# Partition sums for RMSNorm and LayerNorm moved to split float32r matmuls, with buffers laid over existing ones

A Trainium2 kernel in raw Bass, reviewed for correctness before it was run.

## The reference

~~~python
import jax, jax.numpy as jnp
from jax import lax
import numpy as np
D_MODEL = 2048
BATCH = 1
SEQ = 256
DEPTH = 1
N_META = 16
D_MIX = D_MODEL
D_SC = D_MIX // 2
D_CF = D_MIX - D_SC
SC_WIDTH = 3
CF_WIDTH = 31
D_IN = 3 * D_SC + 2 * D_CF
D_FF = 5632
FFN_RES_SCALE = 0.5
EPS = 1e-6
kernel_name = "hymba_parallel_shortconv_conformer_macaron"
def rmsnorm(x, g):
    xf = x.astype(jnp.float32)
    y = xf * lax.rsqrt(jnp.mean(xf * xf, axis=-1, keepdims=True) + EPS)
    return (y * g.astype(jnp.float32)).astype(x.dtype)
def layernorm(x, g, b):
    xf = x.astype(jnp.float32)
    mu = jnp.mean(xf, axis=-1, keepdims=True)
    var = jnp.mean(jnp.square(xf - mu), axis=-1, keepdims=True)
    y = (xf - mu) * lax.rsqrt(var + EPS)
    return (y * g.astype(jnp.float32) + b.astype(jnp.float32)).astype(x.dtype)
def causal_dwconv(x, w):
    k, c = w.shape
    return lax.conv_general_dilated(
        x, w.astype(x.dtype)[:, None, :], window_strides=(1,), padding=[(k - 1, 0)],
        dimension_numbers=("NWC", "WIO", "NWC"), feature_group_count=c)
def swiglu(h, w_gate, w_up, w_down):
    return (jax.nn.silu(h @ w_gate) * (h @ w_up)) @ w_down
def setup_inputs(seed: int = 0) -> dict:
    key = jax.random.key(seed)
    ks = jax.random.split(key, 24)
    f32 = jnp.float32
    nrm = lambda k, shape, scale: (jax.random.normal(k, shape, f32) * scale).astype(f32)
    gain = lambda k, shape: 1.0 + 0.05 * jax.random.normal(k, shape, f32)
    L = DEPTH
    return {
        "x": jax.random.normal(ks[0], (BATCH, SEQ, D_MODEL), f32),
        "meta_tokens": nrm(ks[1], (N_META, D_MODEL), 1.0),
        "ffn1_norm": gain(ks[2], (L, D_MODEL)),
        "ffn1_w_gate": nrm(ks[3], (L, D_MODEL, D_FF), D_MODEL ** -0.5),
        "ffn1_w_up": nrm(ks[4], (L, D_MODEL, D_FF), D_MODEL ** -0.5),
        "ffn1_w_down": nrm(ks[5], (L, D_FF, D_MODEL), D_FF ** -0.5),
        "mix_norm": gain(ks[6], (L, D_MODEL)),
        "w_in": nrm(ks[7], (L, D_MODEL, D_IN), D_MODEL ** -0.5),
        "b_in": nrm(ks[8], (L, D_IN), 0.02),
        "conv_sc_w": nrm(ks[9], (L, SC_WIDTH, D_SC), SC_WIDTH ** -0.5),
        "conv_cf_w": nrm(ks[10], (L, CF_WIDTH, D_CF), CF_WIDTH ** -0.5),
        "conv_cf_b": nrm(ks[11], (L, D_CF), 0.02),
        "ln_cf_g": gain(ks[12], (L, D_CF)),
        "ln_cf_b": nrm(ks[13], (L, D_CF), 0.02),
        "w_out": nrm(ks[14], (L, D_MIX, D_MODEL), D_MIX ** -0.5),
        "ffn2_norm": gain(ks[15], (L, D_MODEL)),
        "ffn2_w_gate": nrm(ks[16], (L, D_MODEL, D_FF), D_MODEL ** -0.5),
        "ffn2_w_up": nrm(ks[17], (L, D_MODEL, D_FF), D_MODEL ** -0.5),
        "ffn2_w_down": nrm(ks[18], (L, D_FF, D_MODEL), D_FF ** -0.5),
        "final_norm": gain(ks[19], (D_MODEL,)),
    }
def token_mixing(h, w_in, b_in, conv_sc_w, conv_cf_w, conv_cf_b, ln_cf_g, ln_cf_b, w_out):
    u = h @ w_in + b_in.astype(h.dtype)
    b_sc = u[..., :D_SC]
    c_sc = u[..., D_SC:2 * D_SC]
    v_sc = u[..., 2 * D_SC:3 * D_SC]
    a_cf = u[..., 3 * D_SC:3 * D_SC + D_CF]
    g_cf = u[..., 3 * D_SC + D_CF:]
    y_sc = b_sc * causal_dwconv(c_sc * v_sc, conv_sc_w)
    z = a_cf * jax.nn.sigmoid(g_cf)
    z = causal_dwconv(z, conv_cf_w) + conv_cf_b.astype(z.dtype)
    y_cf = jax.nn.silu(layernorm(z, ln_cf_g, ln_cf_b))
    return jnp.concatenate([y_sc, y_cf], axis=-1) @ w_out
def reference(x, meta_tokens, ffn1_norm, ffn1_w_gate, ffn1_w_up, ffn1_w_down, mix_norm, w_in, b_in,
              conv_sc_w, conv_cf_w, conv_cf_b, ln_cf_g, ln_cf_b, w_out,
              ffn2_norm, ffn2_w_gate, ffn2_w_up, ffn2_w_down, final_norm):
    bsz = x.shape[0]
    meta = jnp.broadcast_to(meta_tokens.astype(x.dtype)[None], (bsz, N_META, x.shape[-1]))
    hs = jnp.concatenate([meta, x], axis=1)
    for l in range(DEPTH):
        hs = hs + FFN_RES_SCALE * swiglu(rmsnorm(hs, ffn1_norm[l]), ffn1_w_gate[l], ffn1_w_up[l], ffn1_w_down[l])
        hs = hs + token_mixing(rmsnorm(hs, mix_norm[l]), w_in[l], b_in[l], conv_sc_w[l], conv_cf_w[l],
                               conv_cf_b[l], ln_cf_g[l], ln_cf_b[l], w_out[l])
        hs = hs + FFN_RES_SCALE * swiglu(rmsnorm(hs, ffn2_norm[l]), ffn2_w_gate[l], ffn2_w_up[l], ffn2_w_down[l])
    out = rmsnorm(hs, final_norm)
    return out[:, N_META:]
_drawn_inputs = setup_inputs
def setup_inputs(seed=0):
    import zlib
    import numpy as np
    out = dict(_drawn_inputs(seed))
    spreads = {}
    factors = {'b_in': 2.828, 'conv_cf_b': 4.561, 'ln_cf_g': 2.959, 'ln_cf_b': 8.0, 'ffn2_norm': 3.503}
    for name, (base, spread) in spreads.items():
        noise = np.random.default_rng([zlib.crc32(name.encode()), seed]).standard_normal(out[name].shape)
        drawn = base * np.exp(spread * noise) if base else spread * noise
        out[name] = __import__('jax').numpy.asarray(drawn.astype(out[name].dtype))
    for name, factor in factors.items():
        out[name] = (out[name] * factor).astype(out[name].dtype)
    return out
~~~

## The kernel before

This version passed the check below.

Parts that the change does not touch are left out, as marked.

~~~python
from contextlib import ExitStack
import concourse.bass as bass
from concourse import mybir
ALU = mybir.AluOpType
ACT = mybir.ActivationFunctionType
F32 = mybir.dt.float32
F32R = mybir.dt.float32r
P = 128
EPS = 1e-6
BLOCK = 1024
RING = 4
BANK = 512
SET = 4
def build(nc, x, meta_tokens, ffn1_norm, ffn1_w_gate, ffn1_w_up, ffn1_w_down, mix_norm, w_in, b_in,
          conv_sc_w, conv_cf_w, conv_cf_b, ln_cf_g, ln_cf_b, w_out,
          ffn2_norm, ffn2_w_gate, ffn2_w_up, ffn2_w_down, final_norm, out):
    D = x.shape[2]
    SEQ = x.shape[1]
    META = meta_tokens.shape[0]
    T = META + SEQ
    FF = ffn1_w_gate.shape[2]
    KD = D // P
    KF = FF // P
    DS = conv_sc_w.shape[2]
    KS = DS // P
    SCW = conv_sc_w.shape[1]
    CFW = conv_cf_w.shape[1]
    PAD = CFW - 1 - META
    HALVES = SEQ // P
    ALL = slice(0, T)
    KEPT = slice(META, T)
    G_FF = KF // 2
    G_D = KD // SET
    G_MIX = KS // 2
    G_B = KS // SET
    N_GU = 2 * KD // 4
    N_DOWN = KF // 2
    N_B = KD // 2
    N_OUT = KS // 2
    sizes = [("gu1", G_FF, N_GU), ("down1", G_D, N_DOWN), ("ag", G_MIX, N_GU), ("cv", G_MIX, N_GU),
             ("b", G_B, N_B), ("out_sc", G_D, N_OUT), ("out_cf", G_D, N_OUT),
             ("gu2", G_FF, N_GU), ("down2", G_D, N_DOWN)]
    block0, group0, n_groups, n_blocks = {}, {}, {}, {}
# ... lines 44 to 50 left out
    with ExitStack() as ctx:
        def sb(name, shape, dt=F32):
            return ctx.enter_context(nc.sbuf_tensor(name, shape, dt))
        def sem(name):
            return ctx.enter_context(nc.semaphore(name))
        ps = ctx.enter_context(nc.psum_tensor("ps", [P, 2 * SET, BANK], F32))
        ROW_BLOCK, BUFFER = T, 4 * T
        sb("to_rows", [P, (192 - nc.sbuf_base) % 256 // 32 * 8])
        x_at = nc.sbuf_base
        sb("x_region", [P, 2 * KD * T])
        a_at = nc.sbuf_base
        sb("a_region", [P, 2 * KF * T])
        gain1 = sb("gain1", [P, KD])
        raw = [sb(f"raw{i}", [P, BLOCK]) for i in range(RING)]
        w_at = nc.sbuf_base
        sb("w_region", [P, 2 * RING * BUFFER])
        assert w_at % 256 == 0 and x_at % 256 == a_at % 256 == 192 and 4 * BUFFER % 256 == 0
        sq = sb("sq", [P, 2, T])
        step = sb("step", [P, 2, T])
        sq_sum = step[:, 0, :]
        rstd = sb("rstd", [P, T])
        tok = sb("tok", [P, 4, HALVES])
        tok_sums = sb("tok_sums", [P, HALVES, G_D])
        t12 = sb("t12", [P, 4, T])
        t1, t2 = t12[:, 0:2, :], t12[:, 2:4, :]
        res = sb("res", [P, KD, T])
        par = sb("par", [P, 4, P])
        ident = sb("ident", [P, P])
        ones = sb("ones", [P, P])
        x_sums, meta_sum = tok[:, 0:3, :].rearrange("p s h -> p h s"), tok[:, 3, 0:1]
        def at(name, offset, shape, dt=F32):
            return nc.alloc_sbuf_tensor_at(name, shape, dt, offset=offset)
        x_hi = at("x_hi", x_at, [P, KD, T], F32R)
        x_lo = at("x_lo", x_at + 4 * KD * T, [P, KD, T], F32R)
        x2_hi = at("x2_hi", x_at + 0, [P, KD, SEQ], F32R)
        x2_lo = at("x2_lo", x_at + 0 + 4 * KD * SEQ, [P, KD, SEQ], F32R)
        def weights(name, rows, pitch, shift):
            n = BLOCK // rows
            lead = shift(0) % 32 // 4
            both = [[at(f"{name}_{part}{s}", w_at + 4 * (BUFFER * (RING * b + s) - lead) + shift(s),
                        [P, rows, pitch], F32R)[:, :, lead:lead + n] for s in range(RING)]
                    for b, part in enumerate(("hi", "lo"))]
            assert all(shift(s) + 4 * ((rows - 1) * pitch + n) <= 4 * BUFFER for s in range(RING))
            return both
        NEAR = SEQ + -(-(SCW - 1) // 4) * 4
        w_rows = weights("w_rows", 4, ROW_BLOCK, lambda s: 0)
        w_class = [weights(f"w_class{q}_", 4, 256, lambda s: 256 // 4 * q) for q in range(4)]
        w_same = [weights(f"w_same{q}_", 2, BANK, lambda s: 256 // 4 * q) for q in range(4)]
# ... lines 99 to 109 left out
        def block_weights(phase, g, i):
            s = slot(phase, g, i)
            if phase in ("gu1", "ag"):
                both = w_rows if isinstance(g, int) and g == 0 else w_class[i // 2]
            elif phase == "down1":
                a, b = down_rows[i]
                both = w_same[a % 4] if b == a + 4 else w_next[a % 4]
# ... lines 117 to 146 left out
        ln_rstd = at("ln_rstd", ln_at + 2 * tile_bytes, [P, SEQ])
        zd = at("zd", ln_at + 3 * tile_bytes, [P, 2, SEQ])
        PRODUCTS = 6
        tap_product = at("tap_product", ln_at + 5 * tile_bytes, [P, PRODUCTS, 2, SEQ])
        assert ln_at + (5 + 2 * PRODUCTS) * tile_bytes <= a_at + 4 * 2 * KF * T
        rows0 = [("mix", mix_norm[0], KD), ("ffn2", ffn2_norm[0], KD),
                 ("cf_b", conv_cf_b[0], KS), ("ln_g", ln_cf_g[0], KS),
                 ("ln_b", ln_cf_b[0], KS)]
        row0, used = {}, 0
        for name, _, n in rows0:
            row0[name] = used
            used += n
        row0["sc_w"] = used
        n_rows = [used + SCW * KS, b_in.shape[1] // P, P, CFW * KS - P]
        def param(name, i):
            if name == "ffn1":
                return gain1[:, i:i + 1]
            return par[:, 0, row0[name] + i:row0[name] + i + 1]
        def bias_in(i):
            return par[:, 1, i:i + 1]
        def cf_tap(k, c):
            row = k * KS + c
            return par[:, 2 + row // P, row % P:row % P + 1]
        raw_loaded = [sem(f"raw_loaded{i}") for i in range(RING)]
        hi_ready = sem("hi_ready")
        lo_ready = sem("lo_ready")
        block_used = sem("block_used")
        emptied = sem("emptied")
        gain_loaded, gain_turned, gain_ready = sem("gain_loaded"), sem("gain_turned"), sem("gain_ready")
        par_loaded, x_loaded = sem("par_loaded"), [sem(f"x_loaded{i}") for i in range(4)]
        meta_loaded, meta_turned, meta_ready = sem("meta_loaded"), sem("meta_turned"), sem("meta_ready")
        first_hi, first_lo, x_squared = sem("first_hi"), sem("first_lo"), sem("x_squared")
        first_loaded = [sem("first_loaded0"), sem("first_loaded1")]
        ones_set, ident_zero, ident_set = sem("ones_set"), sem("ident_zero"), sem("ident_set")
        par_turned, par_ready, x_turned = sem("par_turned"), sem("par_ready"), sem("x_turned")
        gain_of = {"start": "ffn1", "down1": "mix", "out_cf": "ffn2"}
        xhi_ready, xlo_ready, sq_ready, sum_ready, stats_done, var_ready, sd_ready, newton = (
            {n: sem(f"{what}_{n}") for n in gain_of}
            for what in ("xhi_ready", "xlo_ready", "sq_ready", "sum_ready", "stats_done", "var_ready",
                         "sd_ready", "newton"))
        silu_ready, prod_ready, ahi_ready, alo_ready = (
            {n: sem(f"{what}_{n}") for n in ("gu1", "gu2")}
            for what in ("silu_ready", "prod_ready", "ahi_ready", "alo_ready"))
        pad_set, sig_ready, z_ready = sem("pad_set"), sem("sig_ready"), sem("z_ready")
        c_ready, cv_ready, sc_step = sem("c_ready"), sem("cv_ready"), sem("sc_step")
        cf_step, ln_added = sem("cf_step"), sem("ln_added")
        cf_first, cf_second, cf_product = sem("cf_first"), sem("cf_second"), sem("cf_product")
        sc_first = sem("sc_first")
        gain_spread, tile_done = sem("gain_spread"), sem("tile_done")
        sums_set, tok_read = sem("sums_set"), sem("tok_read")
        last_var_sum, last_var = sem("last_var_sum"), sem("last_var")
        last_sd = sem("last_sd")
        last_newton = [sem(f"last_newton{h}") for h in range(HALVES)]
        ysc_ready, ysc_hi, ysc_lo = sem("ysc_ready"), sem("ysc_hi"), sem("ysc_lo")
        ln_mean_done, ln_mu_set, centred = sem("ln_mean_done"), sem("ln_mu_set"), sem("centred")
        ln_sq, ln_var_sum, ln_var_done = sem("ln_sq"), sem("ln_var_sum"), sem("ln_var_done")
        ln_folded, gain_halved = sem("ln_folded"), sem("gain_halved")
        ln_var, ln_sd, ln_newton, normed = sem("ln_var"), sem("ln_sd"), sem("ln_newton"), sem("normed")
        ycf_ready, ycf_hi, ycf_lo = sem("ycf_ready"), sem("ycf_hi"), sem("ycf_lo")
        o_scaled, o_scaled_s, stored = sem("o_scaled"), sem("o_scaled_s"), sem("stored")
# ... lines 207 to 209 left out
        def before_block(phase, g, i):
            return block0[phase] + i + n_blocks[phase] * g
        def slot(phase, g, i):
            return (n_blocks[phase] * g + i) % RING if isinstance(g, int) else i % RING
        def turn(phase, g, i):
            if isinstance(g, int):
# ... lines 216 to 246 left out
        width = {"gu1": T, "down1": T, "ag": T, "cv": NEAR, "b": SEQ, "out_sc": SEQ, "out_cf": SEQ,
                 "gu2": SEQ, "down2": SEQ}
        def tokens(phase):
            return slice(T - width[phase], T)
        STEPS = CFW - 1
# ... lines 252 to 267 left out
        HALF_BLOCK = slice(0, 2), slice(2, 4)
# ... lines 269 to 360 left out
        def _(pe):
# ... lines 362 to 372 left out
            def start_between(i):
# ... lines 374 to 376 left out
                if i == 5:
                    pe.wait_ge(par_loaded, 16 * (len(rows0) + 4))
                    pe.wait_ge(emptied, KD)
                    for s in range(4):
                        pe.transpose(ps[:, 4, s * P:s * P + n_rows[s]], par_rows[0:n_rows[s], s, :],
                                     ident[0:n_rows[s], 0:n_rows[s]]).then_inc(par_turned, 1)
            pe.wait_ge(ones_set, 1)
            def keep_warm(n):
                for _ in range(n):
                    pe.matmul(ps[:, 0, 0:P], ones[:, :], ones[:, :], start=True, stop=True)
            keep_warm(7)
            pe.wait_ge(ident_set, 1)
            pe.wait_ge(gain_loaded, 16)
            pe.transpose(ps[:, 3, 0:KD], gain_rows[:, :], ident[0:KD, 0:KD]).then_inc(gain_turned, 1)
            keep_warm(3)
            turn_pair(0)
            pe.wait_ge(meta_loaded, 16 * HALVES)
            for h in range(HALVES):
                m = pe.transpose(ps[:, 7, h * P:(h + 1) * P], m_rows[:, h, :], ident[:, :])
            m.then_inc(meta_turned, 1)
            turn_pair(1)
            keep_warm(4)
            def product(bank, n, w_high, w_low, act_high, act_low, first, last):
                dst = ps[:, bank, 0:n]
                pe.matmul(dst, w_high, act_high, start=first, stop=False)
                pe.matmul(dst, w_high, act_low, start=False, stop=False)
                return pe.matmul(dst, w_low, act_high, start=False, stop=last)
            def start_group(phase, g):
                if phase != "gu1" or not isinstance(g, int) or g > 0:
                    pe.wait_ge(emptied, banks_before(phase, g) - SET)
            def start_block(phase, g, i):
                pe.wait_ge(lo_ready, before_block(phase, g, i) + 1)
            def square_sums(norm, phase):
                pe.wait_ge(sum_ready[norm], 5 if norm == "start" else KD)
                pe.matmul(ps[:, 7, 0:width[phase]], ones[:, :], sq_sum[:, tokens(phase)],
                          start=True, stop=True).then_inc(stats_done[norm], 1)
                pe.wait_ge(stats_done[norm], 1)
            def paired(phase, norm):
                toks = tokens(phase)
                def body(g, parity):
                    first_group = isinstance(g, int) and g == 0
                    start_group(phase, g)
                    if norm and isinstance(g, int) and g == 1:
                        pe.wait_ge(var_ready[norm], 1)
                        if norm == "start":
                            pe.wait_ge(par_ready, 4)
                    for i in range(n_blocks[phase]):
                        s = slot(phase, g, i)
                        opening = norm == "start" and first_group
                        if opening and i == 0:
                            pe.wait_ge(first_lo, 1)
# ... lines 428 to 430 left out
                        for j, c in ([(j, c) for j in range(2) for c in range(4)] if phase in ("cv", "gu2")
# ... lines 432 to 435 left out
                                if opening and i == 0 and c == 2 and j == 0:
                                    start_block(phase, g, i)
                                cols = slice(j * P, (j + 1) * P)
                                bank = SET * parity + 2 * (i % 2) + j
                                moving = ((x2_hi[:, k, :], x2_lo[:, k, :]) if phase == "gu2"
                                          else (x_hi[:, k, toks], x_lo[:, k, toks]))
                                m = product(bank, width[phase], w_hi[:, c, cols], w_lo[:, c, cols],
                                            *moving, k == 0, k == KD - 1)
                        m.then_inc(block_used, 1)
                        if norm and first_group and i == (6 if norm == "start" else 3):
# ... lines 446 to 482 left out
            def last_group(g):
# ... lines 484 to 500 left out
                for i in range(split):
# ... lines 502 to 507 left out
                    if i == N_DOWN // 2 and g < G_D - 1:
                        if g == 0:
                            pe.wait_ge(emptied, banks_before("down2", 0))
                        for h in range(HALVES):
                            for j in range(SET):
                                m = pe.transpose(ps[:, HALVES * (g + 1) + h, j * P:(j + 1) * P],
                                                 res[:, SET * g + j, META + h * P:META + (h + 1) * P], ident[:, :])
                            m.then_inc(res_turned, 1)
                    if i == N_DOWN // 2 and g == G_D - 1:
                        pe.wait_ge(ident_doubled, 1)
                        for h in range(HALVES):
                            for j in range(SET):
                                pe.matmul(ps[:, HALVES * g + h, j * P:(j + 1) * P],
                                          res[:, SET * g + j, META + h * P:META + (h + 1) * P], ident[:, :],
                                          start=False, stop=False)
                if split < N_DOWN:
                    for h in range(HALVES):
                        for i in range(split, N_DOWN):
                            if h == 0:
                                start_block("down2", g, i)
                            m = half_block(i, h)
                        m.then_inc(tile_done, 1)
            def layernorm_sums(b):
                if b == 6:
                    pe.wait_ge(ln_added, KS)
                    pe.wait_ge(emptied, banks_before("out_sc", 1))
                    pe.matmul(ps[:, 0, SEQ:2 * SEQ], ones[:, :], ln_sum[:, :],
                              start=True, stop=True).then_inc(ln_mean_done, 1)
                    pe.wait_ge(ln_mean_done, 1)
                if b == 10:
                    pe.wait_ge(ln_var_sum, 1)
                    pe.wait_ge(emptied, banks_before("out_sc", 2))
                    pe.matmul(ps[:, SET, SEQ:2 * SEQ], ones[:, :], ln_sum[:, :],
                              start=True, stop=True).then_inc(ln_var_done, 1)
                    pe.wait_ge(ln_var_done, 1)
                if b == 7:
                    pe.wait_ge(ln_mu_set, 1)
                if b == 11:
                    pe.wait_ge(ln_var, 1)
            paired("gu1", "start")
            for g in range(G_D):
                pairs_group("down1", g, down_rows, a1_hi, a1_lo)
            paired("ag", "down1")
            paired("cv", None)
            for g in range(G_B):
                pairs_group("b", g, b_rows, x_hi, x_lo)
            pe.wait_ge(block_used, block0["out_sc"])
            for g in range(G_D):
                single_group("out_sc", g, g % 2, y_hi, y_lo, 0, slice(0, SEQ), KS,
                             ysc_lo, lambda i: i + 1, layernorm_sums)
            for g in range(G_D):
                single_group("out_cf", g, g % 2, y_hi, y_lo, KS, slice(0, SEQ), KS,
                             ycf_lo, lambda i: i // 2 + 1)
            paired("gu2", "out_cf")
            for g in range(G_D):
                last_group(g)
        @block.scalar
        def _(act):
            act.dma_start(gain_rows[0:KD, :], ffn1_norm[0].rearrange("(r p) -> r p", p=P)).then_inc(gain_loaded, 16)
            def high(phase, g, i):
                s = slot(phase, g, i)
# ... lines 569 to 579 left out
            def square(phase, norm, t):
                toks = tokens(phase)
                if t >= 2:
                    act.wait_ge(sum_ready[norm], t - 1)
                act.activation(sq[:, t % 2, toks], res[:, t, toks], ACT.Square).then_inc(sq_ready[norm], 1)
            def token_squares(g, h):
# ... lines 586 to 603 left out
            def finish(now, phase, g, at_step):
# ... lines 605 to 625 left out
                if phase == "ag" and at_step == 0:
                    act.wait_ge(emptied, read + 4)
                    for j in range(2):
                        act.activation(t2[:, j, :], t2[:, j, :], ACT.Sigmoid,
                                       bias=bias_in(4 * KS + 2 * g + j)).then_inc(sig_ready, 1)
                if phase == "cv" and at_step == 0:
                    act.wait_ge(emptied, read + 2)
                    for j in range(2):
                        act.activation(t1[:, j, 0:NEAR], t1[:, j, 0:NEAR], ACT.Identity,
                                       bias=bias_in(KS + 2 * g + j)).then_inc(c_ready, 1)
                if phase == "cv" and at_step == 1:
                    for c in (2 * g, 2 * g + 1):
# ... lines 638 to 666 left out
            def layernorm(b):
                if b == 10:
                    act.wait_ge(centred, 1)
                    act.wait_ge(ysc_lo, KS // 2)
                    act.activation(y_f[:, :, :], zc[:, :, :], ACT.Square).then_inc(ln_sq, 1)
                if b == 13:
                    act.wait_ge(ln_var, 1)
                    act.activation(step[:, 1, 0:SEQ], step[:, 0, 0:SEQ], ACT.Sqrt).then_inc(ln_sd, 1)
                if b in (16, 18):
# ... lines 676 to 689 left out
            act.wait_ge(gain_turned, 1)
            act.activation(gain1[:, :], ps[:, 3, 0:KD], ACT.Copy).then_inc(gain_ready, 1)
            act.wait_ge(gain_ready, 1)
            act.wait_ge(first_loaded[0], 16)
# ... lines 694 to 767 left out
        def _(dve):
            dve.memset(ones[:, :], 1.0).then_inc(ones_set, 1)
            def low(phase, g, i):
                s = slot(phase, g, i)
                dve.wait_ge(hi_ready, before_block(phase, g, i) + 1)
                w_hi, w_lo = block_weights(phase, g, i)
                dve.tensor_tensor(w_lo, raw_rows(phase, s), w_hi.bitcast(F32),
                                  ALU.subtract).then_inc(lo_ready, 1)
            def operand(phase, norm, t):
                toks = tokens(phase)
                dve.wait_ge(xhi_ready[norm], t + 1)
                high, low_part = ((x2_hi[:, t, :], x2_lo[:, t, :]) if phase == "gu2"
                                  else (x_hi[:, t, toks], x_lo[:, t, toks]))
                dve.scalar_tensor_tensor(low_part, res[:, t, toks], param(gain_of[norm], t),
                                         high.bitcast(F32), ALU.mult,
                                         ALU.subtract).then_inc(xlo_ready[norm], 1)
            def add_square(phase, norm, t):
                toks = tokens(phase)
                dve.wait_ge(sq_ready[norm], t + 1)
                if t == 0:
                    dve.tensor_copy(sq_sum[:, toks], sq[:, 0, toks]).then_inc(sum_ready[norm], 1)
                else:
                    dve.wait_ge(sum_ready[norm], t)
                    dve.tensor_tensor(sq_sum[:, toks], sq_sum[:, toks], sq[:, t % 2, toks],
                                      ALU.add).then_inc(sum_ready[norm], 1)
            def inverse(sd, y, sd_done, steps):
                dve.wait_ge(sd_done, 1)
                dve.reciprocal(y, sd).then_inc(steps, 1)
            def inverse_root(dst, var, sd, y, q, sd_done, steps):
                inverse(sd, y, sd_done, steps)
                newton_step(dst, var, y, q, steps)
            def newton_step(dst, var, y, q, steps):
                dve.wait_ge(steps, 1)
                dve.tensor_tensor(q, var, y, ALU.mult).then_inc(steps, 1)
                dve.wait_ge(steps, 2)
                dve.tensor_tensor(q, q, y, ALU.mult).then_inc(steps, 1)
                dve.wait_ge(steps, 3)
                dve.tensor_scalar(q, q, -0.5, 1.5, ALU.mult, ALU.add).then_inc(steps, 1)
                dve.wait_ge(steps, 4)
                dve.tensor_tensor(dst, q, y, ALU.mult).then_inc(steps, 1)
                dve.wait_ge(steps, 5)
            def over_two(row, w, n=2):
                return row.unsqueeze(1).broadcast_to([P, n, w])
            def finish(phase, g, at_step):
                if not phase:
                    return
                bank = SET * ((g if isinstance(g, int) else parity_of[0]) % 2)
                w, toks = width[phase], tokens(phase)
                read = banks_before(phase, g)
                ended = before_block(phase, g, n_blocks[phase])
                if phase in ("gu1", "ag", "cv", "gu2"):
                    if at_step == 0:
                        factor = over_two(rstd[:, toks], w)
                        dve.wait_ge(block_used, ended)
                        dve.tensor_tensor(t1[:, :, 0:w], ps[:, bank:bank + 2, 0:w], factor,
                                          ALU.mult).then_inc(emptied, 2)
                        dve.tensor_tensor(t2[:, :, 0:w], ps[:, bank + 2:bank + 4, 0:w], factor,
                                          ALU.mult).then_inc(emptied, 2)
                if phase in ("gu1", "gu2"):
# ... lines 827 to 831 left out
                    if at_step == 2:
                        dve.wait_ge(ahi_ready[phase], g + 1)
                        pair = bass.ds(2 * g, 2)
                        dve.tensor_tensor(a_of[phase][1][:, pair, 0:w], t2[:, :, 0:w], a_of[phase][0][:, pair, 0:w].bitcast(F32),
                                          ALU.subtract).then_inc(alo_ready[phase], 1)
                if phase == "ag" and at_step == 1:
                    dve.wait_ge(emptied, read + 4)
# ... lines 839 to 860 left out
                if phase == "b" and at_step == 0:
# ... lines 862 to 870 left out
                    for c in range(SET * g, SET * (g + 1), 2):
                        dve.wait_ge(ysc_hi, c // 2 + 1)
                        dve.tensor_tensor(y_lo[:, c:c + 2, :], y_f[:, c:c + 2, :], y_hi[:, c:c + 2, :].bitcast(F32),
                                          ALU.subtract).then_inc(ysc_lo, 1)
                if phase in ("down1", "out_sc", "out_cf"):
                    if at_step == 0:
# ... lines 877 to 900 left out
            def token_gain(g, h):
# ... lines 902 to 905 left out
                dve.wait_ge(sums_set, HALVES * g + h + 1)
                cols = slice(BANK * g, BANK * (g + 1))
                dve.tensor_tensor(o_tok[:, h, cols], o_tok[:, h, cols], gain_tok[:, cols],
                                  ALU.mult).then_inc(tok_read, 1)
            def conv_adds(phase, b):
                for pair, n, q in steps_after(phase, b):
                    tiles = slice(2 * pair, 2 * pair + 2)
                    if n == 0:
                        dve.wait_ge(cf_first, 2 * (pair + 1))
                        dve.wait_ge(cf_second, 2 * (pair + 1))
                    if n < STEPS - 1:
                        dst = zd[:, :, :] if n % 2 else zc[:, tiles, :]
                        products = 2 * (q - pair) + 2
                        dve.wait_ge(cf_product, products)
                        if n >= 2:
                            dve.wait_ge(cf_step, q - 1)
                        dve.tensor_tensor(dst, dst, tap_product[:, q % PRODUCTS, :, :],
                                          ALU.add).then_inc(cf_step, 1)
                    else:
                        dve.wait_ge(cf_step, q)
                        dve.tensor_tensor(zc[:, tiles, :], zc[:, tiles, :], zd[:, :, :],
                                          ALU.add).then_inc(cf_step, 1)
                        dve.wait_ge(cf_step, q + 1)
                        for c in (2 * pair, 2 * pair + 1):
                            if c == 0:
                                dve.tensor_copy(ln_sum[:, :], zc[:, 0, :]).then_inc(ln_added, 1)
                            else:
                                dve.wait_ge(ln_added, c)
                                dve.tensor_tensor(ln_sum[:, :], ln_sum[:, :], zc[:, c, :],
                                                  ALU.add).then_inc(ln_added, 1)
            def layernorm(b):
                if b == 8:
                    dve.wait_ge(ln_mean_done, 1)
                    dve.tensor_scalar(ln_mu[:, :], ps[:, 0, SEQ:2 * SEQ], 1.0 / DS, None,
                                      ALU.mult).then_inc(ln_mu_set, 1)
                    dve.wait_ge(ln_mu_set, 1)
                    dve.tensor_tensor(zc[:, :, :], zc[:, :, :], over_two(ln_mu[:, :], SEQ, KS),
                                      ALU.subtract).then_inc(centred, 1)
                if b == 10:
                    dve.wait_ge(ln_sq, 1)
                    dve.tensor_tensor(y_f[:, 0:4, :], y_f[:, 0:4, :], y_f[:, 4:8, :], ALU.add).then_inc(ln_folded, 1)
                    dve.wait_ge(ln_folded, 1)
                    dve.tensor_tensor(y_f[:, 0:2, :], y_f[:, 0:2, :], y_f[:, 2:4, :], ALU.add).then_inc(ln_folded, 1)
                    dve.wait_ge(ln_folded, 2)
                    dve.tensor_tensor(ln_sum[:, :], y_f[:, 0, :], y_f[:, 1, :], ALU.add).then_inc(ln_var_sum, 1)
                if b == 11:
                    dve.wait_ge(ln_var_done, 1)
                    dve.tensor_scalar(step[:, 0, 0:SEQ], ps[:, SET, SEQ:2 * SEQ], 1.0 / DS, EPS, ALU.mult,
                                      ALU.add).then_inc(ln_var, 1)
                if b == 13:
                    inverse(step[:, 1, 0:SEQ], ln_mu[:, :], ln_sd, ln_newton)
                if b == 16:
                    low_y(0)
                    norm_half(1)
            def layernorm_first(b):
                if b == 14:
                    newton_step(ln_rstd[:, :], step[:, 0, 0:SEQ], ln_mu[:, :], sq[:, 1, 0:SEQ], ln_newton)
                    norm_half(0)
                if b == 18:
                    low_y(1)
            def norm_half(n):
                half = slice(SET * n, SET * (n + 1))
                dve.tensor_tensor(zc[:, half, :], zc[:, half, :], over_two(ln_rstd[:, :], SEQ, SET),
                                  ALU.mult).then_inc(normed, 1)
            def low_y(n):
                half = slice(SET * n, SET * (n + 1))
                dve.wait_ge(ycf_hi, n + 1)
                dve.tensor_tensor(y_lo[:, KS + half.start:KS + half.stop, :], y_f[:, half, :],
                                  y_hi[:, KS + half.start:KS + half.stop, :].bitcast(F32),
                                  ALU.subtract).then_inc(ycf_lo, 1)
            def copy_pair(q):
                dve.wait_ge(x_turned, 2 * q + 2)
                dve.tensor_copy(res[:, 2 * q:2 * q + 2, META:T],
                                ps[:, 4 + q % 3, :].rearrange("p (c t) -> p c t", c=2)).then_inc(emptied, 2)
            copy_pair(0)
            dve.wait_ge(meta_turned, 1)
            dve.tensor_copy(res[:, :, 0:META],
                            ps[:, 7, 0:HALVES * P].rearrange("p (c t) -> p c t", t=META)).then_inc(meta_ready, 1)
            copy_pair(1)
            dve.wait_ge(first_hi, 1)
            dve.tensor_tensor(w_rows[1][0][:, HALF_BLOCK[0], :], raw_rows("gu1", 0)[:, HALF_BLOCK[0], :],
                              w_rows[0][0][:, HALF_BLOCK[0], :].bitcast(F32), ALU.subtract).then_inc(first_lo, 1)
            for t in (0, 1):
                operand("gu1", "start", t)
            dve.wait_ge(hi_ready, 1)
            dve.tensor_tensor(w_rows[1][0][:, HALF_BLOCK[1], :], raw_rows("gu1", 0)[:, HALF_BLOCK[1], :],
                              w_rows[0][0][:, HALF_BLOCK[1], :].bitcast(F32), ALU.subtract).then_inc(lo_ready, 1)
            for t in (2, 3):
                operand("gu1", "start", t)
# ... lines 995 to 999 left out
                for t in range(4 * q, 4 * q + 4):
                    operand("gu1", "start", t)
                low("gu1", 0, 2 * q + 1)
            dve.wait_ge(ident_set, 1)
            dve.tensor_reduce(sq_sum[:, 0:META], ident[:, :].rearrange("p (c t) -> p t c", t=META),
                              mybir.AxisListType.X, ALU.add).then_inc(sum_ready["start"], 1)
            dve.wait_ge(x_squared, 1 + 2 * HALVES)
            dve.tensor_tensor(x_sums[:, :, 2], x_sums[:, :, 0], x_sums[:, :, 1],
                              ALU.add).then_inc(sum_ready["start"], 1)
            dve.wait_ge(sum_ready["start"], 2)
            dve.tensor_scalar(sq_sum[:, 0:META], sq_sum[:, 0:META], meta_sum, None,
                              ALU.mult).then_inc(sum_ready["start"], 1)
            for h in range(HALVES):
                dve.tensor_scalar(sq_sum[:, META + h * P:META + (h + 1) * P], ident[:, :], x_sums[:, h, 2:3], None,
                                  ALU.mult).then_inc(sum_ready["start"], 1)
            parity_of = [0]
            def phase_blocks(phase, norm=None, between=None, first=None):
                def body(g, parity):
                    parity_of[0] = 1 - parity
                    for i in range(n_blocks[phase]):
                        if not (phase == "gu1" and isinstance(g, int) and g == 0):
                            low(phase, g, i)
                        if first:
                            first(n_blocks[phase] * g + i)
                        at_step = i - 3 if phase == "out_sc" and g == G_D - 1 else i - 2
                        if at_step in (0, 1, 2):
                            finish(*previous(phase, g), at_step)
                        if norm and isinstance(g, int) and g == 0 and i == 7:
                            toks = tokens(phase)
                            dve.wait_ge(stats_done[norm], 1)
                            dve.tensor_scalar(step[:, 0, toks], ps[:, 7, 0:width[phase]], 1.0 / D, EPS,
                                              ALU.mult, ALU.add).then_inc(var_ready[norm], 1)
                        if norm and isinstance(g, int) and g == 1 and i == 1:
                            toks = tokens(phase)
                            inverse_root(rstd[:, toks], step[:, 0, toks], step[:, 1, toks], sq[:, 0, toks],
                                         sq[:, 1, toks], sd_ready[norm], newton[norm])
                        if between:
                            between(n_blocks[phase] * g + i)
                return body
            def run(phase, norm=None, between=None, first=None):
                over_all_but_two(dve, phase, phase_blocks(phase, norm, between, first))
            run("gu1", "start")
            run("down1")
            def ag_between(b):
                if b == 4:
# ... lines 1045 to 1086 left out
_INS = ["x", "meta_tokens", "ffn1_norm", "ffn1_w_gate", "ffn1_w_up", "ffn1_w_down", "mix_norm", "w_in",
        "b_in", "conv_sc_w", "conv_cf_w", "conv_cf_b", "ln_cf_g", "ln_cf_b", "w_out",
        "ffn2_norm", "ffn2_w_gate", "ffn2_w_up", "ffn2_w_down", "final_norm"]
def kernel(**inputs):
# ... lines 1091 to 1095 left out
    for name in _INS:
        a = np.ascontiguousarray(inputs[name])
        arrays[f"in_{name}"] = a
        args.append(nc.dram_tensor(f"in_{name}", a.shape, mybir.dt.from_np(a.dtype), kind="ExternalInput").ap())
    out = nc.dram_tensor("out_y", inputs["x"].shape, F32, kind="ExternalOutput").ap()
# ... lines 1101 to 1103 left out
~~~

## The change

Five times the kernel sums a [128, tokens] tile over partitions with an all-ones fp32 matmul: three RMSNorm statistics, plus the LayerNorm mean and variance. The change runs these sums as float32r. The Vector engine splits each total into a rounded high part and the remainder, and TensorE accumulates ones times high and ones times low in one PSUM group. The two parts reuse the idle `sq` buffer and `ones` gets a float32r view, so no SBUF is added. Two new semaphores, numbered by `nth_sum`, order the five uses.

~~~diff
--- before.py
+++ after.py
@@ -64,8 +64,9 @@
         raw = [sb(f"raw{i}", [P, BLOCK]) for i in range(RING)]
         w_at = nc.sbuf_base
         sb("w_region", [P, 2 * RING * BUFFER])
         assert w_at % 256 == 0 and x_at % 256 == a_at % 256 == 192 and 4 * BUFFER % 256 == 0
+        sq_at = nc.sbuf_base
         sq = sb("sq", [P, 2, T])
         step = sb("step", [P, 2, T])
         sq_sum = step[:, 0, :]
         rstd = sb("rstd", [P, T])
@@ -75,12 +76,16 @@
         t1, t2 = t12[:, 0:2, :], t12[:, 2:4, :]
         res = sb("res", [P, KD, T])
         par = sb("par", [P, 4, P])
         ident = sb("ident", [P, P])
+        ones_at = nc.sbuf_base
         ones = sb("ones", [P, P])
         x_sums, meta_sum = tok[:, 0:3, :].rearrange("p s h -> p h s"), tok[:, 3, 0:1]
         def at(name, offset, shape, dt=F32):
             return nc.alloc_sbuf_tensor_at(name, shape, dt, offset=offset)
+        sum_hi = at("sum_hi", sq_at, [P, T], F32R)
+        sum_lo = at("sum_lo", sq_at + 4 * T, [P, T], F32R)
+        ones_r = at("ones_r", ones_at, [P, P], F32R)
         x_hi = at("x_hi", x_at, [P, KD, T], F32R)
         x_lo = at("x_lo", x_at + 4 * KD * T, [P, KD, T], F32R)
         x2_hi = at("x2_hi", x_at + 0, [P, KD, SEQ], F32R)
         x2_lo = at("x2_lo", x_at + 0 + 4 * KD * SEQ, [P, KD, SEQ], F32R)
@@ -176,10 +181,12 @@
         par_loaded, x_loaded = sem("par_loaded"), [sem(f"x_loaded{i}") for i in range(4)]
         meta_loaded, meta_turned, meta_ready = sem("meta_loaded"), sem("meta_turned"), sem("meta_ready")
         first_hi, first_lo, x_squared = sem("first_hi"), sem("first_lo"), sem("x_squared")
         first_loaded = [sem("first_loaded0"), sem("first_loaded1")]
+        sum_high, sum_low = sem("sum_high"), sem("sum_low")
         ones_set, ident_zero, ident_set = sem("ones_set"), sem("ident_zero"), sem("ident_set")
         par_turned, par_ready, x_turned = sem("par_turned"), sem("par_ready"), sem("x_turned")
+        nth_sum = {"start": 1, "down1": 2, "ln_mean": 3, "ln_var": 4, "out_cf": 5}
         gain_of = {"start": "ffn1", "down1": "mix", "out_cf": "ffn2"}
         xhi_ready, xlo_ready, sq_ready, sum_ready, stats_done, var_ready, sd_ready, newton = (
             {n: sem(f"{what}_{n}") for n in gain_of}
             for what in ("xhi_ready", "xlo_ready", "sq_ready", "sum_ready", "stats_done", "var_ready",
@@ -405,12 +412,14 @@
                 if phase != "gu1" or not isinstance(g, int) or g > 0:
                     pe.wait_ge(emptied, banks_before(phase, g) - SET)
             def start_block(phase, g, i):
                 pe.wait_ge(lo_ready, before_block(phase, g, i) + 1)
+            def sum_over_partitions(dst, toks):
+                pe.matmul(dst, ones_r[:, :], sum_hi[:, toks], start=True, stop=False)
+                return pe.matmul(dst, ones_r[:, :], sum_lo[:, toks], start=False, stop=True)
             def square_sums(norm, phase):
-                pe.wait_ge(sum_ready[norm], 5 if norm == "start" else KD)
-                pe.matmul(ps[:, 7, 0:width[phase]], ones[:, :], sq_sum[:, tokens(phase)],
-                          start=True, stop=True).then_inc(stats_done[norm], 1)
+                pe.wait_ge(sum_low, nth_sum[norm])
+                sum_over_partitions(ps[:, 7, 0:width[phase]], tokens(phase)).then_inc(stats_done[norm], 1)
                 pe.wait_ge(stats_done[norm], 1)
             def paired(phase, norm):
                 toks = tokens(phase)
                 def body(g, parity):
@@ -528,18 +537,16 @@
                             m = half_block(i, h)
                         m.then_inc(tile_done, 1)
             def layernorm_sums(b):
                 if b == 6:
-                    pe.wait_ge(ln_added, KS)
+                    pe.wait_ge(sum_low, nth_sum["ln_mean"])
                     pe.wait_ge(emptied, banks_before("out_sc", 1))
-                    pe.matmul(ps[:, 0, SEQ:2 * SEQ], ones[:, :], ln_sum[:, :],
-                              start=True, stop=True).then_inc(ln_mean_done, 1)
+                    sum_over_partitions(ps[:, 0, SEQ:2 * SEQ], slice(0, SEQ)).then_inc(ln_mean_done, 1)
                     pe.wait_ge(ln_mean_done, 1)
                 if b == 10:
-                    pe.wait_ge(ln_var_sum, 1)
+                    pe.wait_ge(sum_low, nth_sum["ln_var"])
                     pe.wait_ge(emptied, banks_before("out_sc", 2))
-                    pe.matmul(ps[:, SET, SEQ:2 * SEQ], ones[:, :], ln_sum[:, :],
-                              start=True, stop=True).then_inc(ln_var_done, 1)
+                    sum_over_partitions(ps[:, SET, SEQ:2 * SEQ], slice(0, SEQ)).then_inc(ln_var_done, 1)
                     pe.wait_ge(ln_var_done, 1)
                 if b == 7:
                     pe.wait_ge(ln_mu_set, 1)
                 if b == 11:
@@ -780,8 +787,13 @@
                                   else (x_hi[:, t, toks], x_lo[:, t, toks]))
                 dve.scalar_tensor_tensor(low_part, res[:, t, toks], param(gain_of[norm], t),
                                          high.bitcast(F32), ALU.mult,
                                          ALU.subtract).then_inc(xlo_ready[norm], 1)
+            def split_sum(total, toks, n):
+                dve.tensor_copy(sum_hi[:, toks], total).then_inc(sum_high, 1)
+                dve.wait_ge(sum_high, nth_sum[n])
+                dve.tensor_tensor(sum_lo[:, toks], total, sum_hi[:, toks].bitcast(F32),
+                                  ALU.subtract).then_inc(sum_low, 1)
             def add_square(phase, norm, t):
                 toks = tokens(phase)
                 dve.wait_ge(sq_ready[norm], t + 1)
                 if t == 0:
@@ -789,8 +801,11 @@
                 else:
                     dve.wait_ge(sum_ready[norm], t)
                     dve.tensor_tensor(sq_sum[:, toks], sq_sum[:, toks], sq[:, t % 2, toks],
                                       ALU.add).then_inc(sum_ready[norm], 1)
+                if t == KD - 1:
+                    dve.wait_ge(sum_ready[norm], KD)
+                    split_sum(sq_sum[:, toks], toks, norm)
             def inverse(sd, y, sd_done, steps):
                 dve.wait_ge(sd_done, 1)
                 dve.reciprocal(y, sd).then_inc(steps, 1)
             def inverse_root(dst, var, sd, y, q, sd_done, steps):
@@ -932,8 +947,11 @@
                             else:
                                 dve.wait_ge(ln_added, c)
                                 dve.tensor_tensor(ln_sum[:, :], ln_sum[:, :], zc[:, c, :],
                                                   ALU.add).then_inc(ln_added, 1)
+                            if c == KS - 1:
+                                dve.wait_ge(ln_added, KS)
+                                split_sum(ln_sum[:, :], slice(0, SEQ), "ln_mean")
             def layernorm(b):
                 if b == 8:
                     dve.wait_ge(ln_mean_done, 1)
                     dve.tensor_scalar(ln_mu[:, :], ps[:, 0, SEQ:2 * SEQ], 1.0 / DS, None,
@@ -947,8 +965,10 @@
                     dve.wait_ge(ln_folded, 1)
                     dve.tensor_tensor(y_f[:, 0:2, :], y_f[:, 0:2, :], y_f[:, 2:4, :], ALU.add).then_inc(ln_folded, 1)
                     dve.wait_ge(ln_folded, 2)
                     dve.tensor_tensor(ln_sum[:, :], y_f[:, 0, :], y_f[:, 1, :], ALU.add).then_inc(ln_var_sum, 1)
+                    dve.wait_ge(ln_var_sum, 1)
+                    split_sum(ln_sum[:, :], slice(0, SEQ), "ln_var")
                 if b == 11:
                     dve.wait_ge(ln_var_done, 1)
                     dve.tensor_scalar(step[:, 0, 0:SEQ], ps[:, SET, SEQ:2 * SEQ], 1.0 / DS, EPS, ALU.mult,
                                       ALU.add).then_inc(ln_var, 1)
@@ -1011,8 +1031,10 @@
                               ALU.mult).then_inc(sum_ready["start"], 1)
             for h in range(HALVES):
                 dve.tensor_scalar(sq_sum[:, META + h * P:META + (h + 1) * P], ident[:, :], x_sums[:, h, 2:3], None,
                                   ALU.mult).then_inc(sum_ready["start"], 1)
+            dve.wait_ge(sum_ready["start"], 5)
+            split_sum(sq_sum[:, :], ALL, "start")
             parity_of = [0]
             def phase_blocks(phase, norm=None, between=None, first=None):
                 def body(g, parity):
                     parity_of[0] = 1 - parity
~~~

## The check

The check is the build for the chip, then a run in the instruction-level simulator with its race detector on. The run must end, and the outputs must be finite and agree with the reference within bounds. The ways it can end:

A. it passes
B. a data race: two accesses to the same memory (SBUF, PSUM or DRAM) that nothing orders, a PSUM bank conflict among them
C. a semaphore race: a wait that different increments can meet, or an increment or clear that is not ordered with a wait and can change what the wait sees
D. deadlock or hang: instructions wait on each other for ever, whether the build finds the cycle, the simulator stops, or the run times out
E. NaN or inf turns up in an output or on the way
F. wrong values: finite, but they differ from the reference by more than the check allows
G. a read of memory that was never written or still holds another tile's data, or an access out of bounds
H. the build refuses the kernel: no space, an operand or instruction that the hardware rules do not allow, or a check of the builder such as low-precision accumulation
I. the chip stops the program with an error

## The review, before the run

**`sq` reused as `sum_hi`/`sum_lo` (main risk).** `sum_hi` covers `sq[:, 0, :]`, and `sum_lo` at `sq_at + 4 * T` covers `sq[:, 1, :]`.

- RMSNorm totals (`down1`, `out_cf`): the last square, t = 15, sits in half 1 and t = 14 in half 0. `dve.wait_ge(sum_ready[norm], KD)` completes both adds before `split_sum` overwrites either half. ACT's last write to each half was already awaited through `sq_ready`.
- After each RMSNorm sum, `inverse_root` writes both halves. DVE has by then waited on `stats_done[norm]`, so TensorE's reads are over.
- `ln_mean`: the previous visible DVE user of `sq` is the `down1` Newton chain, closed by `dve.wait_ge(steps, 5)`. TensorE's earlier read is closed by `stats_done`.
- `ln_var` overwrites at b == 10, after DVE's `wait_ge(ln_mean_done, 1)` at b == 8.
- `newton_step` uses `sq[:, 1, 0:SEQ]` at b == 14, after `wait_ge(ln_var_done, 1)` at b == 11.
- ACT's `square` for t = 0, 1 has no wait of its own. ACT has waited on `ln_var` at b == 13, which follows `ln_var_done`, so the `out_cf` squares come after TensorE's read. For `down1`, the Sqrt behind `sd_ready` must follow `var_ready["start"]`, which DVE raises after `stats_done`. The line that waits is omitted.

**The totals.** `sq_sum` is `step[:, 0, :]`. DVE rewrites it as the variance only after `stats_done`, which follows `sum_low` and thus the subtraction's read. `ln_sum` is rewritten at b == 10, after `ln_mean_done`. In `split_sum`, the same-engine read of `sum_hi` is guarded by `wait_ge(sum_high, nth_sum[n])`.

**Counts.** Program order is start, down1, ln_mean, ln_var, out_cf, matching 1 to 5. Each path emits one increment of each semaphore: `t == KD - 1` once per norm, `c == KS - 1` once at pair 3, `ln_var` once, start once. All increments are DVE's, so no wait can be met by another path's increment. The start wait of 5 matches reduce 1, add 1, meta multiply 1 and two halves.

**Deadlock.** The new waits sit where TensorE waited for the same totals, and `split_sum` waits only on DVE's own earlier increments. At the start, the low parts of all eight `gu1` blocks of group 0 precede the split, as they preceded the total before. No new cycle.

**PSUM.** The first matmul has `start=True, stop=False` and the second `start=False, stop=True`, adjacent on one engine, so the second adds. The first clears a whole bank, exactly as the old single matmul did. At out_sc b == 6 the group in flight uses banks 4–7 while the sum uses bank 0. At b == 10 it uses banks 0–3 while the sum uses bank 4. The `emptied` waits remain. DVE reads after a completion increment, and TensorE waits for `ln_mu_set` or `ln_var` before reuse.

**Shapes and addresses.** The token slices agree between split and matmul: 0:272 for start and down1, 16:272 for out_cf, 0:256 for LayerNorm. Every column read has been written. `sq_at` is a multiple of 256, since the weight region is 34816 bytes. The tensors between `sq` and `ones` are multiples of 32 bytes, so `ones_at` is the true address. The widths 272 and 256 are within 512.

**Numerics.** 1.0 is exact in float32r. The remainder carries what the high part drops, so nearly all fp32 accuracy is kept. DVE already writes float32r results for `w_lo` and `x_lo`.

**Least trust: `ones_r`.** The bytes are written by `dve.memset(ones[:, :], 1.0)` as F32 and read under another tensor name as F32R. The data is initialised, and TensorE waits on `ones_set`. What stays open is whether the build objects to a float32r operand whose own name has no rounding writer. Overlaid tensors are routine here, but every visible F32R operand is written under its own name. A second remainder is an omitted line that uses `sq` as scratch around the end of the convolution. The visible structure gives no sign of one.

Chances: A 82%, B 5%, C 1%, D 2%, E 1%, F 2%, G 1%, H 6%, I 0%.

Forecast: A.

## The result

The version read memory that it had not written, or went out of bounds.

~~~text
RuntimeError: Attempt to read data for sbuf tensor ones_r_51 (id: 27) accessed memory that's potentially conflicting with
  - ones (line 53, 
~~~

## The repair

A later version passed the same check. Against the failing version:

~~~diff
--- before.py
+++ after.py
@@ -71,26 +71,25 @@
         sq_sum = step[:, 0, :]
         rstd = sb("rstd", [P, T])
         tok = sb("tok", [P, 4, HALVES])
         tok_sums = sb("tok_sums", [P, HALVES, G_D])
         t12 = sb("t12", [P, 4, T])
         t1, t2 = t12[:, 0:2, :], t12[:, 2:4, :]
         res = sb("res", [P, KD, T])
         par = sb("par", [P, 4, P])
         ident = sb("ident", [P, P])
-        ones_at = nc.sbuf_base
         ones = sb("ones", [P, P])
+        ones_r = sb("ones_r", [P, P], F32R)
         x_sums, meta_sum = tok[:, 0:3, :].rearrange("p s h -> p h s"), tok[:, 3, 0:1]
         def at(name, offset, shape, dt=F32):
             return nc.alloc_sbuf_tensor_at(name, shape, dt, offset=offset)
         sum_hi = at("sum_hi", sq_at, [P, T], F32R)
         sum_lo = at("sum_lo", sq_at + 4 * T, [P, T], F32R)
-        ones_r = at("ones_r", ones_at, [P, P], F32R)
         x_hi = at("x_hi", x_at, [P, KD, T], F32R)
         x_lo = at("x_lo", x_at + 4 * KD * T, [P, KD, T], F32R)
         x2_hi = at("x2_hi", x_at + 0, [P, KD, SEQ], F32R)
         x2_lo = at("x2_lo", x_at + 0 + 4 * KD * SEQ, [P, KD, SEQ], F32R)
         def weights(name, rows, pitch, shift):
             n = BLOCK // rows
             lead = shift(0) % 32 // 4
             both = [[at(f"{name}_{part}{s}", w_at + 4 * (BUFFER * (RING * b + s) - lead) + shift(s),
                         [P, rows, pitch], F32R)[:, :, lead:lead + n] for s in range(RING)]
@@ -784,19 +783,19 @@
                 toks = tokens(phase)
                 dve.wait_ge(xhi_ready[norm], t + 1)
                 high, low_part = ((x2_hi[:, t, :], x2_lo[:, t, :]) if phase == "gu2"
                                   else (x_hi[:, t, toks], x_lo[:, t, toks]))
                 dve.scalar_tensor_tensor(low_part, res[:, t, toks], param(gain_of[norm], t),
                                          high.bitcast(F32), ALU.mult,
                                          ALU.subtract).then_inc(xlo_ready[norm], 1)
             def split_sum(total, toks, n):
                 dve.tensor_copy(sum_hi[:, toks], total).then_inc(sum_high, 1)
-                dve.wait_ge(sum_high, nth_sum[n])
+                dve.wait_ge(sum_high, 1 + nth_sum[n])
                 dve.tensor_tensor(sum_lo[:, toks], total, sum_hi[:, toks].bitcast(F32),
                                   ALU.subtract).then_inc(sum_low, 1)
             def add_square(phase, norm, t):
                 toks = tokens(phase)
                 dve.wait_ge(sq_ready[norm], t + 1)
                 if t == 0:
                     dve.tensor_copy(sq_sum[:, toks], sq[:, 0, toks]).then_inc(sum_ready[norm], 1)
                 else:
                     dve.wait_ge(sum_ready[norm], t)
@@ -1026,18 +1025,19 @@
             dve.wait_ge(x_squared, 1 + 2 * HALVES)
             dve.tensor_tensor(x_sums[:, :, 2], x_sums[:, :, 0], x_sums[:, :, 1],
                               ALU.add).then_inc(sum_ready["start"], 1)
             dve.wait_ge(sum_ready["start"], 2)
             dve.tensor_scalar(sq_sum[:, 0:META], sq_sum[:, 0:META], meta_sum, None,
                               ALU.mult).then_inc(sum_ready["start"], 1)
             for h in range(HALVES):
                 dve.tensor_scalar(sq_sum[:, META + h * P:META + (h + 1) * P], ident[:, :], x_sums[:, h, 2:3], None,
                                   ALU.mult).then_inc(sum_ready["start"], 1)
+            dve.tensor_copy(ones_r[:, :], ones[:, :]).then_inc(sum_high, 1)
             dve.wait_ge(sum_ready["start"], 5)
             split_sum(sq_sum[:, :], ALL, "start")
             parity_of = [0]
             def phase_blocks(phase, norm=None, between=None, first=None):
                 def body(g, parity):
                     parity_of[0] = 1 - parity
                     for i in range(n_blocks[phase]):
                         if not (phase == "gu1" and isinstance(g, int) and g == 0):
                             low(phase, g, i)
~~~

## Which parts matter

Each of these was run through the same check:

- only the part of the repair at lines 793 to 793 (from `dve.wait_ge(sum_high, nth_sum[n])`) of the failing version: deadlocked ("DeadlockException: Deadlock detected! / simulate(): machine quiescent with 19 timeline(s) still parked — deadlock: /   core 0 I-1087: parked on SemWait { wait: SyncWait { sync_type: semaphore, id: 208, ant_name: Some("res_turned"), wait_mode: sem_ge_imm, wait_value: Some(6), wait_reg: None }, receive_overhead_ns: 8 }")
- only the part of the repair at lines 1035 to 1035 (from `dve.wait_ge(sum_ready["start"], 5)`) of the failing version: failed with a data race ("RaceCondition: Single-core race (core 0) / READ(sum_hi_49) without proper synchronization with prior op WRITE(sum_hi_49) which is DVE instruction #42, but this READ is only synchronized with DVE instructions through #41. / Prior Instruction I-11228 : DVE TensorCopy wait:S[sum_ready_start]>=5 out=[dt.float32r@sum_hi_49_set:[[272, 128], [1, 272]]] in=[dt.float32@step_set:[[544, 128], [1, 272]]]  update:S[sum_high]++1")
- the repair without its part at lines 793 to 793 (from `dve.wait_ge(sum_high, nth_sum[n])`) of the failing version: failed with a data race ("RaceCondition: Single-core race (core 0) / READ(sum_hi_49) without proper synchronization with prior op WRITE(sum_hi_49) which is DVE instruction #42, but this READ is only synchronized with DVE instructions through #41. / Prior Instruction I-11227 : DVE TensorCopy wait:S[sum_ready_start]>=5 out=[dt.float32r@sum_hi_49_set:[[272, 128], [1, 272]]] in=[dt.float32@step_set:[[544, 128], [1, 272]]]  update:S[sum_high]++1")
- the repair without its part at lines 1035 to 1035 (from `dve.wait_ge(sum_ready["start"], 5)`) of the failing version: deadlocked ("DeadlockException: Deadlock detected! / simulate(): machine quiescent with 19 timeline(s) still parked — deadlock: /   core 0 I-1086: parked on SemWait { wait: SyncWait { sync_type: semaphore, id: 208, ant_name: Some("res_turned"), wait_mode: sem_ge_imm, wait_value: Some(6), wait_reg: None }, receive_overhead_ns: 8 }")

## Why

**The fault.** Three parts of the failing version cause it:

- `ones = sb("ones", [P, P])`
- `ones_r = at("ones_r", ones_at, [P, P], F32R)`
- `sum_over_partitions`, which reads `ones_r[:, :]` as the stationary operand

The visible writer of those bytes is `dve.memset(ones[:, :], 1.0)`, under the name `ones`. No visible line writes `ones_r`; its only visible appearances are the declaration and the two matmul reads. TensorE's first visible reader, in code order, is `square_sums` for "start". Here the simulator refused a matmul's read of bytes that still belonged to another tensor. Its message says so, naming `ones_r_51` as the tensor read and `ones` as a tensor it conflicts with. The bytes hold 1.0 and `ones_set` orders the write; what is missing is a write through `ones_r`.

The other overlays show the contrast. `sum_hi` and `sum_lo` lie over `sq`, but `split_sum` writes both under their own names before TensorE reads them. They stay in place in the passing repair.

**The repair.** It has three parts.

1. `ones_r = sb("ones_r", [P, P], F32R)` gives the operand its own 512 bytes per partition. Removing `ones_at` and the old `at` line follows from that.
2. `dve.tensor_copy(ones_r[:, :], ones[:, :]).then_inc(sum_high, 1)` gives `ones_r` a writer under its own name and float32r dtype.
3. `dve.wait_ge(sum_high, 1 + nth_sum[n])` corrects the count for that extra increment.

Part 3 has no bearing on the reported read by itself. It is required once part 2 counts on `sum_high`. The new write is also ordered for TensorE: DVE waits until both copies are done, the subtraction then raises `sum_low`, and TensorE waits on `sum_low`.

**What the part runs decide.**

- **Part 2 without part 3** (run with and without part 1) gives a data race. The copy into `ones_r` already brings `sum_high` to 1. The wait for `nth_sum["start"]`, which is 1, can therefore pass before the copy into `sum_hi` has finished. The message agrees: the read of `sum_hi_49` is unsynchronized with the `TensorCopy` that waited on `sum_ready_start` at 5.
- **Part 3 without part 2** (again with and without part 1) deadlocks. In DVE's order, `split_sum` for "start" first raises `sum_high` to 1, then waits for 2. The next increment is in the `split_sum` for "down1", later in DVE's own stream, so DVE waits on itself. TensorE then waits for `sum_low`. The quoted line shows one of 19 parked timelines, a wait for `res_turned` at 6. TensorE raises that semaphore in `last_group`, which comes after `square_sums` in its code, so this waiter is downstream.

The repair gives the operand a real writer of its own. Since the value read is 1.0 either way, it satisfies the ownership rule rather than correcting a wrong number.

**What is not settled.** Every partial run stopped on the count of `sum_high`, so none isolates part 1. Parts 2 and 3 with the old overlay, where the copy would take the bytes over in place, were not run. Reading `ones` through a `bitcast` to float32r was not run. The message is cut inside its first listed conflict, so further entries are unknown. The build took this one; nothing shows whether a float32r operand without a float32r writer would meet some other objection in the simulator.

## On a chip

Probably only the checker objects: the address holds 1.0 from the memset, `ones_set` orders it, and no visible line overwrites it. This rests on the code and on the Trainium skill's page "SBUF — State Buffer", which describes an operand as a start address with step and count pairs, so a tensor's name has no part in it. How a float32r matmul treats bytes written as fp32 is not shown, and nothing was run on a chip.

## The review in hindsight

The review named the right place and forecast the wrong outcome. It wrote: "The data is initialised, and TensorE waits on `ones_set`." That closed the suspicion by address: some writer had put 1.0 there, so the read was taken as safe. It did not check whether a write through one tensor name allows a read through another.

The remaining doubt was put to the wrong judge: "whether the build objects to a float32r operand whose own name has no rounding writer." That gave H 6% and G 1%, although the missing writer under `ones_r` is what G describes.

The review's next sentence held the evidence: "every visible F32R operand is written under its own name." Listing writers per name shows it before any run. `sum_hi` has `tensor_copy`, `sum_lo` has `tensor_tensor`, `w_lo` and `x_lo` have their subtractions, and `ones_r` has none. "Overlaid tensors are routine here" does not cover this one: the overlays whose writers are printed, such as `w_lo` and `x_lo`, are written under their own names before they are read.

The counts, the order of the five sums and the reuse of `sq` were judged safe, and the passing repair keeps all of them apart from the offset of one.

## What to carry to other kernels

When a change lays a second named tensor over an existing one, list the writers and readers of each name separately. In this check, a name that is read but never written failed even though its bytes held the right data under the other name. When a fix adds an increment to a semaphore that already has numbered waits, recount every wait on it and raise those whose count must now include the new increment. Here it comes before all five waits, so all move by one: the increment alone gave a race and the moved wait alone gave a deadlock.
